# A change to a kernel

A Trainium2 kernel in Tile. Each change is traced through the code before it is run; then its result is given, and at the end why.

## The inputs

From the reference program:

~~~python
D_MODEL = 1024
BATCH = 1
SEQ = 1024
DEPTH = 2
CTX_LEN = 256
GRID_W = 64
N_EVEN = (DEPTH + 1) // 2
N_ODD = DEPTH // 2
NORM_EPS = 1e-6
F32 = jnp.float32
LRU_WIDTH = D_MODEL
LRU_HEADS = 8
LRU_HEAD_DIM = LRU_WIDTH // LRU_HEADS
LRU_CONV = 4
LRU_C = 8.0
S5_WIDTH = D_MODEL // 2
S5_GROUP = 16
S5_GROUPS = S5_WIDTH // S5_GROUP
S5_STATE = 64
S5_DT_MIN = 1e-3
S5_DT_MAX = 1e-1
EVEN_SPLITS = (LRU_WIDTH, 2 * LRU_WIDTH, 2 * LRU_WIDTH + S5_WIDTH)
EVEN_IN = 2 * LRU_WIDTH + 2 * S5_WIDTH
EVEN_MIX = LRU_WIDTH + S5_WIDTH
MLA_HEADS = 8
MLA_Q_RANK = 384
MLA_KV_RANK = 256
MLA_NOPE = 128
MLA_ROPE = 64
MLA_V = 128
MLA_WIDTH = MLA_HEADS * MLA_V
MLA_SPLITS = (MLA_Q_RANK, MLA_Q_RANK + MLA_KV_RANK, MLA_Q_RANK + MLA_KV_RANK + MLA_ROPE)
MLA_IN = MLA_Q_RANK + MLA_KV_RANK + MLA_ROPE + MLA_WIDTH
MLA_SCALE = 1.0 / math.sqrt(MLA_NOPE + MLA_ROPE)
ROPE_AXIS = MLA_ROPE // 2
ROPE_BASE = 10000.0
Q_BLOCK = 128
kernel_name = 'hybrid_rglru_s5_mla_prefix_dit'
~~~

The reference program's inputs, by name, type and shape:

~~~text
x: float32 [1, 1024, 1024]
c: float32 [1, 1024]
ctx: float32 [1, 256, 1024]
c_ctx: float32 [1024]
norm_g: float32 [2, 1024]
mod_w: float32 [2, 1024, 3072]
mod_b: float32 [2, 3072]
ev_w_in: float32 [1, 1024, 3072]
lru_conv_w: float32 [1, 4, 1024]
lru_conv_b: float32 [1, 1024]
lru_wr: float32 [1, 2, 8, 128, 128]
lru_br: float32 [1, 2, 1024]
lru_wi: float32 [1, 2, 8, 128, 128]
lru_bi: float32 [1, 2, 1024]
lru_lam: float32 [1, 2, 1024]
s5_lam_re: float32 [1, 2, 32, 64]
s5_lam_im: float32 [1, 2, 32, 64]
s5_log_dt: float32 [1, 2, 32, 64]
s5_b_re: float32 [1, 2, 32, 64, 16]
s5_b_im: float32 [1, 2, 32, 64, 16]
s5_c_re: float32 [1, 2, 32, 16, 64]
s5_c_im: float32 [1, 2, 32, 16, 64]
s5_d: float32 [1, 32, 16]
s5_glu_w: float32 [1, 512, 512]
s5_glu_b: float32 [1, 512]
ev_w_out: float32 [1, 1536, 1024]
mla_w_in: float32 [1, 1024, 1728]
mla_q_norm: float32 [1, 384]
mla_w_uq: float32 [1, 384, 1536]
mla_kv_norm: float32 [1, 256]
mla_w_ukv: float32 [1, 256, 2048]
mla_w_out: float32 [1, 1024, 1024]
final_g: float32 [1024]
~~~

## The kernel

This version passes the check below. Parts that the changes do not touch are left out, as marked.

~~~python
import math
from contextlib import ExitStack
import numpy as np
import concourse.bass as bass
import concourse.tile as tile
from concourse import mybir
F32 = mybir.dt.float32
F32R = mybir.dt.float32r
AF = mybir.ActivationFunctionType
ALU = mybir.AluOpType
PSUM = bass.MemoryType.PSUM
DRAM = bass.MemoryType.DRAM
NCTX, NLAT, NT = 256, 1024, 1280
BLK = ((0, 256), (256, 512), (768, 512))
SEG = ((0, 256, 1), (256, 1024, 0))
CH, NCH = 8, 160
EXT = NCH + 32
MAGIC = 1.5 * 2.0 ** 23
TWO_PI = float(np.float32(6.283185))
ONE_PI = TWO_PI / 2
INV_2PI = 1.0 / (2.0 * math.pi)
C1 = 6.28125
C2 = float(np.float32(np.round((2 * math.pi - C1) * 2 ** 21) / 2 ** 21))
C3 = 2 * math.pi - C1 - C2
EPS = 1e-6
SCALE = 1.0 / math.sqrt(192.0)
def shape_constants():
    ident = np.eye(128, dtype=np.float32)
# ... lines 29 to 56 left out
ROPE_ORDER = np.concatenate([np.arange(0, 16), np.arange(32, 48), np.arange(16, 32), np.arange(48, 64)])
# ... lines 58 to 61 left out
    def chan(a):
        return a.reshape(*a.shape[:-1], -1, 128)
    def wtiles(w, n=128):
        k, m = w.shape
        return w.reshape(k // 128, 128, m // n, n).transpose(2, 1, 0, 3)
    def states(a):
        return a[0].transpose(0, 2, 1).reshape(128, 32)
# ... lines 69 to 104 left out
class Kernel:
    def __init__(self, ctx, tc, t):
        self.tc, self.nc, self.t = tc, tc.nc, t
        self.const = ctx.enter_context(tc.tile_pool(name="const", bufs=1))
        self.dram = ctx.enter_context(tc.tile_pool(name="dram", bufs=1, space=DRAM))
        self.n = 0
    def pool(self, name, side="left", space=None):
        kw = {"space": space} if space else {"side": side}
        return self.tc.alloc_tile_pool(name=name, bufs=1, **kw)
    def tl(self, pool, shape, tag, bufs, dtype=F32):
        self.n += 1
        return pool.tile(shape, dtype, name=f"{tag}_{self.n}", tag=tag, bufs=bufs)
    def big(self, shape=(128, NT), dtype=F32, name="b"):
        self.n += 1
        return self.slots.tile(list(shape), dtype, name=f"{name}_{self.n}", tag="big", bufs=self.nslots)
    def far(self, shape=(128, NT), dtype=F32, name="f"):
        self.n += 1
        return self.rslots.tile(list(shape), dtype, name=f"{name}_{self.n}", tag="far", bufs=16)
    def bank(self, shape, tag, bufs):
        return self.tl(self.ps, shape, tag, bufs)
    def split(self, raw, pool, tag, bufs, shape):
        nc = self.nc
        self.n += 1
        hi = pool.tile(shape, F32R, name=f"{tag}_hi_{self.n}", tag=tag + "h", bufs=bufs)
        nc.scalar.copy(hi, raw)
        lo = pool.tile(shape, F32R, name=f"{tag}_lo_{self.n}", tag=tag + "l", bufs=bufs)
        nc.vector.tensor_sub(lo, raw, hi.bitcast(F32))
        return hi, lo
    def weights(self, src, k, n=128):
        nc = self.nc
        self.n += 1
        raw = self.wp.tile([128, k, n], F32, name=f"wraw_{self.n}", tag="wraw", bufs=2)
        nc.sync.dma_start(raw, src)
        return self.split(raw, self.wp, "w", 2, [128, k, n])
    def mm3(self, out, w, x, start, stop):
        mm = self.nc.tensor.matmul
        mm(out, w[0], x[0], start=start, stop=False)
        mm(out, w[0], x[1], start=False, stop=False)
        mm(out, w[1], x[0], start=False, stop=stop)
    def load_const(self):
        nc, t = self.nc, self.t
        def ld(name):
            a = self.const.tile(list(t[name].shape), F32, name=f"c_{name}", tag=f"c_{name}")
            nc.sync.dma_start(a, t[name])
            return a
# ... lines 150 to 153 left out
        self.ident = ld("ident")
        self.lru, self.dmask, self.s5d = ld("lru"), ld("dmask"), ld("s5d")
        c = self.const
        self.ones = c.tile([128, 128], F32, name="ones")
        nc.vector.memset(self.ones, 1.0)
        self.eps = c.tile([128, 1], F32, name="eps")
        nc.vector.memset(self.eps, EPS)
        self.half_pi = c.tile([128, 1], F32, name="half_pi")
        nc.vector.memset(self.half_pi, math.pi / 2)
        self.cs = c.tile([128, 8, 32], F32, name="cs")
        nc.vector.memset(self.cs, 0.0)
        nc.scalar.activation(self.cs[:, :, 0:2], self.cT, AF.Silu)
    def modulate(self, parts, out):
        nc, t = self.nc, self.t
        pm = self.bank([128, 512], "s5", 2)
# ... lines 169 to 178 left out
        pt = self.bank([128, 4, 4, 32], "s5", 2)
# ... lines 180 to 186 left out
    def norm_scale(self, mod_sc, layer):
        g = self.gains[:, 8 * layer:8 * layer + 8]
        for i in range(2):
            self.nc.vector.scalar_tensor_tensor(mod_sc[:, i], mod_sc[:, i], 1.0, g, ALU.add, ALU.mult)
    def rstd_from(self, banks, out, n, off=0):
        nc = self.nc
        for ps, s, z in banks:
            nc.scalar.activation(out[:, s:s + z], ps[:, 0:z], AF.Sqrt, bias=self.eps, scale=1.0 / n)
        nc.vector.reciprocal(out, out)
    def s5_setup(self):
        nc, t, c, sp = self.nc, self.t, self.const, self.sp
        tt, ts, stt = nc.vector.tensor_tensor, nc.vector.tensor_scalar, nc.vector.scalar_tensor_tensor
        LR, LI, LD = self.s5p[:, 0], self.s5p[:, 1], self.s5p[:, 2]
        sm = sp.tile([128, 12, 32], F32, name="s5small")
        dt, lr, th, n_, u, den, nr, fr, fi, x1, x2 = (sm[:, i] for i in range(11))
        self.s5_rho = c.tile([128, 32], F32, name="s5rho")
        self.s5_u8 = c.tile([128, 32], F32, name="s5u8")
# ... lines 204 to 212 left out
        NP = 19
        v = sp.tile([128, 32, NP], F32, name="s5v")
        w = sp.tile([128, 32, NP], F32, name="s5w")
# ... lines 216 to 221 left out
        sn = sp.tile([128, 32, NP], F32, name="s5sin")
        hs = sp.tile([128, 32, NP], F32, name="s5half")
        nc.scalar.activation(sn, v, AF.Sin, scale=TWO_PI)
        nc.scalar.activation(hs, v, AF.Sin, scale=ONE_PI)
# ... lines 226 to 247 left out
        bcp = sp.tile([128, 2, 32, 16], F32, name="s5b")
        nc.sync.dma_start(bcp, t["s5bc"][:, 0:2])
        ccp = sp.tile([128, 2, 32, 16], F32, name="s5c")
        nc.sync.dma_start(ccp, t["s5bc"][:, 2:4])
        bb = sp.tile([128, 2, 33, 16], F32, name="s5bb")
        nc.vector.memset(bb[:, :, 32], 0.0)
        tmp = sp.tile([128, 2, 32, 16], F32, name="s5tmp", tag="pad", bufs=2)
# ... lines 255 to 262 left out
        for k in range(2):
            p = sp.tile([128, 32, 32], F32, name=f"s5pad{k}", tag="pad", bufs=2)
# ... lines 265 to 268 left out
        scr = self.dram.tile([16, 128, 5, 2, 128], F32, name="s5scr")
# ... lines 270 to 273 left out
        for ch in range(4):
            g0 = 8 * ch
            gs = slice(g0, g0 + 8)
            for k in range(2):
                V = self.big([128, 8, 8, 16], name="s5V")
# ... lines 279 to 283 left out
                for q in range(2):
# ... lines 285 to 287 left out
                    st = sp.tile([128, 4, 128], F32, name=f"s5st{ch}{k}{q}", tag="st", bufs=2)
# ... lines 289 to 293 left out
            for k in range(2):
                C = self.big([128, 8, 9, 16], name="s5C")
# ... lines 296 to 307 left out
            for q in range(2):
                pk = self.bank([128, 144], "g", 3)
                for g4 in range(4):
                    g = g0 + 4 * q + g4
                    o = pk[32 * g4:32 * g4 + 32]
                    for k in range(2):
                        C = Cs[k][:, 4 * q + g4].rearrange("p m h -> p (m h)")
                        nc.tensor.matmul(o[:, 16:144], pads[k][:, g], C[:, 16:144], start=(k == 0), stop=(k == 1))
                    for k in range(2):
                        both = bb[:, k, g:g + 2].rearrange("p g h -> p (g h)")
                        nc.tensor.matmul(o[:, 0:16], both, Cs[k][:, 4 * q + g4, 0], start=(k == 0), stop=(k == 1))
                Q = 2 * ch + q
                nc.scalar.copy(Kt[:, Q], pk)
                stt(Kt[:, Q, 0:16], self.dmask, self.s5d[:, Q:Q + 1], Kt[:, Q, 0:16], ALU.mult, ALU.add)
        dst = scr[:, :, 4].rearrange("(q b) p g n -> p q b g n", b=2)
# ... lines 323 to 328 left out
    def norm0(self):
        nc, t = self.nc, self.t
        self.sh0 = self.const.tile([128, 2, 8], F32, name="sh0")
        self.sc0 = self.const.tile([128, 2, 8], F32, name="sc0")
# ... lines 333 to 338 left out
        self.norm_scale(self.sc0, 0)
        st = [self.bank([128, z], "g", 3) for _, z in BLK]
        for kt in range(8):
            sq = self.big([128, NT], name="sq")
            nc.scalar.activation(sq, xt[kt], AF.Square)
            for (s, z), p in zip(BLK, st):
                nc.tensor.matmul(p, self.ones, sq[:, s:s + z], start=(kt == 0), stop=(kt == 7))
        rstd = self.big([128, NT], name="rstd0")
        self.rstd_from([(p, s, z) for (s, z), p in zip(BLK, st)], rstd, 1024)
        self.n0 = []
        for kt in range(8):
            x = xt[kt]
            hi = self.far(dtype=F32R, name="n0hi")
            lo = self.far(dtype=F32R, name="n0lo")
            for s, z, i in SEG:
                e = slice(s, s + z)
                nc.vector.scalar_tensor_tensor(x[:, e], x[:, e], self.sc0[:, i, kt:kt + 1], rstd[:, e], ALU.mult, ALU.mult)
                sh = self.sh0[:, i, kt:kt + 1]
                nc.scalar.activation(hi[:, e], x[:, e], AF.Identity, bias=sh)
                nc.vector.scalar_tensor_tensor(lo[:, e], x[:, e], sh, hi.bitcast(F32)[:, e], ALU.add, ALU.subtract)
            self.n0.append((hi, lo))
    def w_in(self, nt, evac, tag="mm"):
        w = self.weights(self.t["w_in"][nt], 8)
        for s, z in BLK:
            p = self.bank([128, z], tag, 3)
            for kt in range(8):
                self.mm3(p, (w[0][:, kt], w[1][:, kt]), tuple(a[:, s:s + z] for a in self.n0[kt]), kt == 0, kt == 7)
            evac(p, s, z)
    def ub(self, i):
        nc = self.nc
        u = self.big([128, CH, NCH], name="uT")
        def evac(p, s, z):
            nc.scalar.copy(u[:, :, s // CH:(s + z) // CH], p.rearrange("p (c j) -> p j c", j=CH))
        self.w_in(16 + i, evac, "mm" if i % 2 == 0 else "g")
        nc.gpsimd.dma_start(self.udr[128 * i:128 * i + 128], u)
    def lru_prep(self):
        nc = self.nc
        lam = self.lru[:, :, 5:7]
        sp = self.const.tile([128, 4, 8, 2], F32, name="lrusp")
        e, s, s2, q = (sp[:, i] for i in range(4))
        tt, ts, stt = nc.vector.tensor_tensor, nc.vector.tensor_scalar, nc.vector.scalar_tensor_tensor
        nc.scalar.activation(e, lam, AF.Abs)
        nc.scalar.activation(e, e, AF.Exp, scale=-1.0)
        ts(s, e, 2.0, None, ALU.add)
        nc.vector.reciprocal(s, s)
        tt(s, s, e, ALU.mult)
        tt(s2, s, s, ALU.mult)
# ... lines 386 to 392 left out
        self.lru_s = self.const.tile([128, 2, 8, 2], F32, name="lrus")
        ts(self.lru_s[:, 0], q, -8.0, None, ALU.mult)
        ts(self.lru_s[:, 1], q, 4.0, None, ALU.mult)
    def head_in(self, h):
# ... lines 397 to 400 left out
        def evac(p, s, z):
            nc.scalar.copy(x[:, s:s + z], p)
            nc.scalar.activation(u[:, s:s + z], p, AF.Identity, bias=cw(4), scale=cw(2))
        self.w_in(h, evac)
        stt = nc.vector.scalar_tensor_tensor
        for s, z, _ in SEG:
# ... lines 407 to 409 left out
        uh = self.big([128, NT], F32R, name="uh")
        nc.scalar.copy(uh, u)
        ul = self.big([128, NT], F32R, name="ul")
        nc.vector.tensor_sub(ul, u, uh.bitcast(F32))
        sg = self.big([128, NT], name="sg")
        def evac_g(p, s, z):
            nc.scalar.activation(sg[:, s:s + z], p, AF.Silu)
        self.w_in(8 + h, evac_g)
        return u, (uh, ul), sg
    def head_mix(self, h, u, us, sg):
        nc = self.nc
        stt, scan = nc.vector.scalar_tensor_tensor, nc.vector.tensor_tensor_scan
        ri = []
        for d in range(2):
            raw = self.tl(self.sp, [128, 2, 128], "gwraw", 3)
            nc.sync.dma_start(raw, self.t["gate_w"][h, :, 2 * d:2 * d + 2])
            gw = self.split(raw, self.sp, "gw", 3, [128, 2, 128])
            r = self.big([128, NT], name="r")
            i = self.big([128, NT], name="i")
            for q, o in ((0, r), (1, i)):
                for s, z in BLK:
                    p = self.bank([128, z], "g", 3)
                    self.mm3(p, (gw[0][:, q], gw[1][:, q]), tuple(a[:, s:s + z] for a in us), True, True)
                    k = 7 + 2 * d + q
                    nc.scalar.activation(o[:, s:s + z], p, AF.Sigmoid, bias=self.lru[:, h, k:k + 1])
            ri.append((r, i))
        ab = []
        for d in range(2):
            r, i = ri[d]
            a = self.big([128, NT], name="a")
            nc.scalar.activation(a, r, AF.Exp, scale=self.lru_s[:, 0, h, d:d + 1])
            nc.scalar.activation(r, r, AF.Tanh, scale=self.lru_s[:, 1, h, d:d + 1])
            ab.append(a)
        for d in range(2):
# ... lines 444 to 460 left out
    def s5_batch(self, b):
        nc, sp = self.nc, self.sp
        tt, ts, scan = nc.vector.tensor_tensor, nc.vector.tensor_scalar, nc.vector.tensor_tensor_scan
        def tl(shape, tag, bufs=1):
            return sp.tile(shape, F32, name=f"{tag}_{b}", tag=tag, bufs=bufs)
        w = tl([128, 5, 2, 128], "s5wt", 2)
        nc.sync.dma_start(w, self.s5scr[b])
        U = tl([128, 2, NCH], "U", 2)
        for g in range(2):
            c0 = (2 * b + g) * 16
            nc.sync.dma_start(U[:, g], self.udr[c0:c0 + 16].rearrange("h j c -> j h c"))
        v = tl([128, 2, NCH], "v")
        cos = tl([128, 2, NCH], "cos")
        sn = tl([128, 2, 2, NCH], "sin")
        gs = slice(2 * b, 2 * b + 2)
        tt(v, self.s5_u8[:, gs].unsqueeze(2).to_broadcast([128, 2, NCH]),
           self.tau.unsqueeze(1).to_broadcast([128, 2, NCH]), ALU.mult)
        ts(cos, v, MAGIC, -MAGIC, ALU.add, ALU.add)
        tt(v, v, cos, ALU.subtract)
        nc.scalar.activation(sn[:, 0], v, AF.Sin, scale=TWO_PI)
        nc.scalar.activation(sn[:, 1], v, AF.Sin, scale=-TWO_PI)
        nc.scalar.activation(cos, v, AF.Abs)
        nc.scalar.activation(cos, cos, AF.Sin, scale=-TWO_PI, bias=self.half_pi)
        rho = tl([128, 2, 2, EXT], "rho")
        for g in range(2):
            nc.scalar.activation(rho[:, :, g], self.mask.unsqueeze(1).to_broadcast([128, 2, EXT]), AF.Copy,
                                 scale=self.s5_rho[:, 2 * b + g:2 * b + g + 1])
        cosb = cos.unsqueeze(1).to_broadcast([128, 2, 2, NCH])
        S = tl([128, 2, 2, NCH], "S")
        for g in range(2):
            p = self.bank([128, 2, NCH], "s5", 2)
            for k in range(2):
                nc.tensor.matmul(p[:, k], w[:, k, g], U[:, g], start=True, stop=True)
            nc.scalar.copy(S[:, :, g], p)
        t2 = tl([128, 2, 2, NCH], "t2")
        G = tl([128, 2, 2, EXT], "G")
        tt(t2, sn, S[:, ::-1], ALU.mult)
        tt(S, S, cosb, ALU.mult)
        tt(G[:, :, :, 0:NCH], S, t2, ALU.add)
        nc.scalar.copy(G[:, :, :, NCH:EXT], G[:, :, :, 0:32])
        H = tl([128, 4 * EXT + 2], "H")
        fl = lambda a: a.rearrange("p k g c -> p (k g c)")
# ... lines 503 to 506 left out
        nc.gpsimd.memset(Hv[64:128, :, :, EXT - 1:EXT], 0.0)
        nc.scalar.copy(Hv[64:128, :, :, 0:32], Hv[64:128, :, :, NCH:EXT])
        Hn = Hv[:, :, :, 0:NCH]
        tt(t2, sn[:, ::-1], Hn[:, ::-1], ALU.mult)
        R = tl([128, 2, 2, NCH], "S")
        tt(R, Hn, cosb, ALU.mult)
        tt(R, R, t2, ALU.add)
        p = self.bank([128, 2, NCH], "s5", 2)
        for g in range(2):
            nc.tensor.matmul(p[:, g], w[:, 4, g], U[:, g], start=True, stop=False)
            nc.tensor.matmul(p[:, g], w[:, 2, g], R[:, 0, g], start=False, stop=False)
            nc.tensor.matmul(p[:, g], w[:, 3, g], R[:, 1, g], start=False, stop=True)
        y = tl([128, 2, NCH], "y")
        nc.scalar.copy(y, p)
        for g in range(2):
            c0 = (2 * b + g) * 16
            nc.gpsimd.dma_start(self.ydr[c0:c0 + 16].rearrange("h j c -> j h c"), y[:, g])
    def s5_gate(self):
        nc = self.nc
        sgb = []
        for i in range(4):
            s_ = self.big([128, CH, NCH], name="sgb")
            def evac(p, s, z, s_=s_):
                nc.scalar.activation(s_[:, :, s // CH:(s + z) // CH], p.rearrange("p (c j) -> p j c", j=CH), AF.Silu)
            self.w_in(20 + i, evac)
            sgb.append(s_)
        return sgb
    def s5_out(self, sgb):
        nc = self.nc
        ys = []
        for i in range(4):
# ... lines 538 to 540 left out
            yh = self.big([128, NT], F32R, name="yh")
            nc.scalar.copy(yh, y)
            yl = self.big([128, NT], F32R, name="yl")
            nc.vector.tensor_sub(yl, y, yh.bitcast(F32))
            ys.append((y, yh, yl))
        for i in range(4):
            w = self.weights(self.t["glu_w"][i], 4)
            g = self.big([128, NT], name="glu")
            for s, z in BLK:
                p = self.bank([128, z], "g", 3)
                for kt in range(4):
                    self.mm3(p, (w[0][:, kt], w[1][:, kt]), (ys[kt][1][:, s:s + z], ys[kt][2][:, s:s + z]), kt == 0, kt == 3)
                nc.scalar.activation(g[:, s:s + z], p, AF.Sigmoid, bias=self.gains[:, 29 + i:30 + i])
            nc.vector.tensor_mul(g, g, ys[i][0])
            m = self.big([128, NT], name="mixb")
            nc.vector.tensor_mul(m.rearrange("p (c j) -> p j c", j=CH), g.rearrange("p (j c) -> p j c", j=CH), sgb[i])
            self.mix[8 + i] = self.split_big(m)
    def split_big(self, m, width=NT, alloc=None):
        nc, alloc = self.nc, alloc or self.big
        hi = alloc([128, width], F32R, name="hi")
        nc.scalar.copy(hi, m)
        lo = alloc([128, width], F32R, name="lo")
        nc.vector.tensor_sub(lo, m, hi.bitcast(F32))
        return hi, lo
    def layer0(self):
        nc, tc = self.nc, self.tc
        self.udr = self.dram.tile([512, CH, NCH], F32, name="udr")
        self.ydr = self.dram.tile([512, CH, NCH], F32, name="ydr")
        self.mixdr = self.dram.tile([8, 128, NT], F32, name="mixdr")
        self.x1dr = self.dram.tile([8, 128, NT], F32, name="x1dr")
        self.slots, self.nslots = self.pool("L"), 11
# ... lines 572 to 579 left out
        for i in range(4):
            self.ub(i)
        prev = None
        for h in range(8):
            cur = self.head_in(h)
            if prev is not None:
                self.head_mix(h - 1, *prev)
            self.s5_batch(2 * h)
            self.s5_batch(2 * h + 1)
            prev = cur
        self.head_mix(7, *prev)
        self.sp.release()
        self.slots.release()
        self.slots, self.nslots = self.pool("B"), 19
# ... lines 594 to 603 left out
        self.gt0, self.sh1, self.sc1, self.gt1 = (k.tile([128, 2, 8], F32, name=n) for n in ("gt0", "sh1", "sc1", "gt1"))
# ... lines 605 to 608 left out
    def out0(self):
# ... lines 610 to 612 left out
        for dt in range(8):
            ws = [self.weights(self.t["w_out"][dt, :, 6 * i:6 * i + 6], 6) for i in range(2)]
            xr = self.big([128, NT], name="xr")
            nc.sync.dma_start(xr, self.t["xT"][dt])
            for (s, z), i in zip(BLK, (1, 0, 0)):
                p = self.bank([128, z], "mm", 3)
                for n, kt in enumerate(order):
                    w = ws[kt // 6]
                    self.mm3(p, (w[0][:, kt % 6], w[1][:, kt % 6]), tuple(a[:, s:s + z] for a in self.mix[kt]), n == 0, n == 11)
                nc.vector.scalar_tensor_tensor(xr[:, s:s + z], p, self.gt0[:, i, dt:dt + 1], xr[:, s:s + z], ALU.mult, ALU.add)
            nc.gpsimd.dma_start(self.x1dr[dt], xr)
# ... lines 624 to 630 left out
        banks = []
        for s, z in BLK:
            p = self.bank([128, z], "g", 3)
            nc.tensor.matmul(p, self.ones, acc[:, s:s + z], start=True, stop=True)
            banks.append((p, s, z))
        self.rstd_from(banks, self.rstd1, 1024)
    def norm1(self):
        nc = self.nc
        self.n1 = []
        for dt in range(8):
            al = self.big if dt < 3 else self.far
            hi = al([128, NT + 2], F32R, name="n1hi")
            lo = al([128, NT + 2], F32R, name="n1lo")
            x = self.big([128, NT + 2], name="n1x")
            nc.sync.dma_start(x[:, 0:256], self.x1dr[dt, :, 0:256])
            nc.sync.dma_start(x[:, 258:], self.x1dr[dt, :, 256:])
            nc.vector.tensor_copy(x[:, 256:258], self.sh1[:, ::-1, dt])
            nc.scalar.copy(hi[:, 256:258], x[:, 256:258])
            nc.vector.tensor_sub(lo[:, 256:258], x[:, 256:258], hi.bitcast(F32)[:, 256:258])
            for s, z, i in ((0, 256, 1), (258, NLAT, 0)):
                e = slice(s, s + z)
                sc = self.sc1[:, i, dt:dt + 1]
                nc.scalar.activation(hi[:, e], x[:, e], AF.Copy, scale=sc)
                nc.vector.scalar_tensor_tensor(lo[:, e], x[:, e], sc, hi.bitcast(F32)[:, e], ALU.mult, ALU.subtract)
            self.n1.append((hi, lo))
    def proj1(self, nt, lat):
        nc = self.nc
        w = self.weights(self.t["mla_in"][nt], 8)
        n = NLAT if lat else NT
        o = self.big([128, n], name="pr")
        bias = self.wp.tile([128, 2], F32, name=f"bias{nt}", tag="bias", bufs=4)
        off = NCTX if lat else 0
        if lat:
            blocks = [(256 + 342 * i, 342) for i in range(3)]
        else:
            blocks = [(0, 258), (258, 512), (770, 512)]
        for s, z in blocks:
            p = self.bank([128, z], "mm", 3)
            for kt in range(8):
                self.mm3(p, (w[0][:, kt], w[1][:, kt]), tuple(a[:, s:s + z] for a in self.n1[kt]), kt == 0, kt == 7)
            if s <= 256 < s + z:
                nc.vector.tensor_copy(bias, p[:, 256 - s:258 - s])
            for a, b in ((s, min(s + z, 256)), (max(s, 258), s + z)):
                if a < b:
                    t0 = a - (2 if a >= 258 else 0)
                    nc.vector.tensor_mul(o[:, t0 - off:t0 - off + b - a], p[:, a - s:b - s], self.rstd1[:, t0:t0 + b - a])
        return o, bias
    def low_rank(self, nts, lat, g0):
        nc = self.nc
        n = NLAT if lat else NT
        segs = ((0, NLAT, 1),) if lat else ((0, NCTX, 0), (NCTX, NLAT, 1))
        blocks = ((0, 512), (512, 512)) if lat else BLK
        os = []
        banks = [self.bank([128, z], "g", 3) for _, z in blocks]
        for m, nt in enumerate(nts):
            o, bias = self.proj1(nt, lat)
            sq = self.big([128, n], name="sq")
            for s, z, i in segs:
                nc.vector.tensor_scalar(o[:, s:s + z], o[:, s:s + z], bias[:, i:i + 1], None, ALU.add)
            nc.scalar.activation(sq, o, AF.Square)
            for (s, z), p in zip(blocks, banks):
                nc.tensor.matmul(p, self.ones, sq[:, s:s + z], start=(m == 0), stop=(m == len(nts) - 1))
            os.append(o)
        r = self.big([128, n], name="rq")
        self.rstd_from([(p, s, z) for (s, z), p in zip(blocks, banks)], r, 128 * len(nts))
        res = []
        for m, o in enumerate(os):
            nc.vector.scalar_tensor_tensor(o, o, self.gains[:, g0 + m:g0 + m + 1], r, ALU.mult, ALU.mult)
            res.append(self.split_big(o, n, self.far if lat else self.big))
        return res
    def rope(self, dst, src, s):
        nc = self.nc
        sw = self.big([128, NLAT], name="sw")
        nc.vector.stream_shuffle(sw, src[:, s:s + NLAT], [(i + 16) % 32 for i in range(32)])
        nc.vector.tensor_mul(sw, sw, self.rope_t[1])
        nc.vector.tensor_mul(dst[:, s:s + NLAT], src[:, s:s + NLAT], self.rope_t[0])
        nc.vector.tensor_add(dst[:, s:s + NLAT], dst[:, s:s + NLAT], sw)
    def layer1(self):
# ... lines 709 to 715 left out
        self.gdr = self.dram.tile([8, 128, NLAT], F32, name="gdr")
        kr, bias = self.proj1(0, False)
        for s, z, i in ((0, NCTX, 0), (NCTX, NLAT, 1)):
            nc.vector.tensor_scalar(kr[:, s:s + z], kr[:, s:s + z], bias[:, i:i + 1], None, ALU.add)
        self.rope(kr, kr, NCTX)
        self.kr = self.split_big(kr)
        self.ckv = self.low_rank((1, 2), False, 27)
        self.cq = self.low_rank((3, 4, 5), True, 24)
        for h in range(8):
            g, bias = self.proj1(6 + h, True)
            nc.scalar.activation(g, g, AF.Silu, bias=bias[:, 1:2])
            nc.gpsimd.dma_start(self.gdr[h], g)
        self.queries()
    def make_q(self, nt):
        w = self.weights(self.t["w_uq"][nt], 3)
        for s in (0, 512):
            p = self.bank([128, 512], "mm", 3)
            for kt in range(3):
                self.mm3(p, (w[0][:, kt], w[1][:, kt]), tuple(a[:, s:s + 512] for a in self.cq[kt]), kt == 0, kt == 2)
            yield slice(s, s + 512), p
    def queries(self):
        nc = self.nc
        self.qdr = self.dram.tile([8, 128, 2, NLAT], F32R, name="qdr")
        self.qrdr = self.dram.tile([8, 128, NLAT], F32R, name="qrdr")
        for pr in range(4):
            q = self.big([128, NLAT], name="qr")
            for e, p in self.make_q(8 + pr):
                nc.scalar.copy(q[:, e], p)
            self.rope(q, q, 0)
            hi, lo = self.split_big(q, NLAT)
            for r in range(2):
                d = self.qrdr[2 * pr + r]
                own, other = slice(64 * r, 64 * r + 64), slice(64 - 64 * r, 128 - 64 * r)
                nc.gpsimd.dma_start(d[own], hi[own])
                nc.gpsimd.dma_start(d[other], lo[own])
            for h in (2 * pr, 2 * pr + 1):
                qh, ql = self.big([128, NLAT], F32R, name="qh"), self.big([128, NLAT], F32R, name="ql")
                for e, p in self.make_q(h):
                    nc.scalar.copy(qh[:, e], p)
                    nc.vector.tensor_sub(ql[:, e], p, qh.bitcast(F32)[:, e])
                nc.gpsimd.dma_start(self.qdr[h, :, 0], qh)
                nc.gpsimd.dma_start(self.qdr[h, :, 1], ql)
    def load_q(self, h):
        nc = self.nc
        q = []
        for i in range(2):
            q.append(self.tl(self.at, [128, NLAT], "q", 4, F32R))
            nc.gpsimd.dma_start(q[i], self.qdr[h, :, i])
        qr = self.tl(self.at, [128, NLAT], "qr", 2, F32R)
        nc.gpsimd.dma_start(qr, self.qrdr[h])
        sg = self.big([128, NLAT], name="sgl")
        nc.sync.dma_start(sg, self.gdr[h])
        return q, qr, sg
    def make_v(self, pr, res):
        nc = self.nc
        w = self.weights(self.t["w_uv"][pr], 2, 256)
        def piece(t):
            p = self.bank([128, 256], "pt", 2)
            for kt in range(2):
                x = tuple(a[:, 128 * t:128 * t + 128] for a in self.ckv[kt])
                self.mm3(p, x, (w[0][:, kt], w[1][:, kt]), kt == 0, kt == 1)
            v = self.tl(self.at, [128, 2, 256], "v", 20, F32R)
            nc.scalar.copy(v[:, 0], p)
            nc.vector.tensor_sub(v[:, 1], p, v.bitcast(F32)[:, 0])
            res[t] = (v[:, 0], v[:, 1])
        return [lambda t=t: piece(t) for t in range(10)]
    def make_k(self, h):
        nc = self.nc
        w = self.weights(self.t["w_uk"][h], 2)
        kh, kl = self.big(dtype=F32R, name="kh"), self.big(dtype=F32R, name="kl")
        def piece(s, z):
            p = self.bank([128, z], "pt", 2)
            for kt in range(2):
                self.mm3(p, (w[0][:, kt], w[1][:, kt]), tuple(a[:, s:s + z] for a in self.ckv[kt]), kt == 0, kt == 1)
            nc.scalar.copy(kh[:, s:s + z], p)
            nc.vector.tensor_sub(kl[:, s:s + z], p, kh.bitcast(F32)[:, s:s + z])
        return (kh, kl), [lambda b=b: piece(*b) for b in BLK]
    def attention(self):
        nc = self.nc
        self.rslots.release()
        self.at = self.pool("at", "right")
        self.odr = self.dram.tile([8, 128, NLAT], F32, name="odr")
        SS = self.tl(self.ps, [128, 2560], "S", 1)
        place = ((0, (256, 512, 0), (768, 512, 512), (0, 256, 1024)), (1280, (256, 512, 256), (768, 512, 768), (0, 256, 0)))
        units = [(h, p) for h in range(8) for p in range(NLAT // 256)]
        st = {}
        mm = nc.tensor.matmul
        def score_part(u, e, n, sm):
            h, p_ = u
            k, q, qr, _, _ = st[h]
            hb = 64 * (h % 2)
            base, *parts = place[e]
            s, z, off = parts[n]
            c0 = 256 * p_ + 128 * e
            qs, ks = slice(c0, c0 + 128), slice(s, s + z)
            d = SS[:, base + off:base + off + z]
            mm(d, q[0][:, qs], k[0][:, ks], start=True, stop=False)
            mm(d, q[0][:, qs], k[1][:, ks], start=False, stop=False)
            mm(d, q[1][:, qs], k[0][:, ks], start=False, stop=False)
            mm(d, qr[:, qs], self.kr[0][:, ks], start=False, stop=False)
            mm(d, qr[hb:hb + 64, qs], self.kr[1][hb:hb + 64, ks], start=False, stop=True)
            nc.vector.reduce_max(sm[:, n:n + 1], d, axis=mybir.AxisListType.X)
        def softmax(e, sm):
            base, *parts = place[e]
            nc.vector.reduce_max(sm[:, 3:4], sm[:, 0:3], axis=mybir.AxisListType.X)
            nc.vector.tensor_scalar(sm[:, 4:5], sm[:, 3:4], -SCALE, None, ALU.mult)
            P = self.big(name="P")
            nc.scalar.activation(P, SS[:, base:base + 1280], AF.Exp, bias=sm[:, 4:5], scale=SCALE, accum_out=sm[:, 5:6])
            nc.vector.reciprocal(sm[:, 6:7], sm[:, 5:6])
            nc.vector.tensor_scalar(P, P, sm[:, 6:7], None, ALU.mult)
            return P, parts
        def flip(sc, t2):
            pt = self.bank([128, 2, 2, 128], "pt", 2)
            for i in range(2):
                for e in range(2):
                    key = 128 * (2 * t2 + i)
                    P, parts = sc[e]
                    off = next(o_ + key - s for s, z, o_ in parts if s <= key < s + z)
                    nc.tensor.transpose(pt[:, i, e], P[:, off:off + 128], self.ident)
            ph = self.tl(self.at, [128, 2, 256], "ph", 3, F32R)
            pl = self.tl(self.at, [128, 2, 256], "pl", 3, F32R)
            ptv = pt.rearrange("p i e q -> p i (e q)")
            nc.scalar.copy(ph, ptv)
            nc.vector.tensor_sub(pl, ptv, ph.bitcast(F32))
            return ph, pl
        def weigh(u, pv, t2, pp, vs):
            h = u[0]
            for i in range(2):
                t = 2 * t2 + i
                vv = tuple(a[:, 128 * (h % 2):128 * (h % 2) + 128] for a in vs[h // 2][t])
                self.mm3(pv, vv, (pp[0][:, i], pp[1][:, i]), t == 0, t == 9)
        def finish(u, pv):
            h, p_ = u
            _, _, _, sg, o = st[h]
            cs = slice(256 * p_, 256 * p_ + 256)
            nc.vector.tensor_mul(o[:, cs], pv, sg[:, cs])
            if p_ == 3:
                nc.gpsimd.dma_start(self.odr[h], o)
        with self.tc.manual_schedule():
            extra = []
            def fill(n=1):
                for _ in range(n):
                    if extra:
                        extra.pop(0)()
            vs = {0: [None] * 10}
            for f in self.make_v(0, vs[0]):
                f()
            st[0] = self.load_q(0)
            kk, fs = self.make_k(0)
            for f in fs:
                f()
            st[0] = (kk, *st[0], self.big([128, NLAT], name="oh"))
            prev = None
            for n in range(len(units) + 1):
                u = units[n] if n < len(units) else None
                if u and u[0] < 7:
                    h = u[0] + 1
                    if u[1] == 0:
                        nq = self.load_q(h)
                        if h % 2 == 0:
                            vs[h // 2] = [None] * 10
                            vfs = self.make_v(h // 2, vs[h // 2])
                    if u[1] == 1:
                        nk, fs = self.make_k(h)
                        extra += fs
                        st[h] = (nk, *nq, self.big([128, NLAT], name="oh"))
                    if h % 2 == 0:
                        extra += vfs[:3]
                        vfs = vfs[3:]
                if u:
                    sm = [self.tl(self.at, [128, 8], "sm", 6) for _ in range(2)]
                    score_part(u, 0, 0, sm[0])
                    score_part(u, 0, 1, sm[0])
                if prev:
                    pu, sc, late = prev
                    if late:
                        late()
                    fill()
                    pv = self.bank([128, 256], "pv", 1)
                    pp = {0: flip(sc, 0)}
                    pp[1] = flip(sc, 1)
                if u:
                    score_part(u, 0, 2, sm[0])
                    P0 = softmax(0, sm[0])
                if prev:
                    weigh(pu, pv, 0, pp[0], vs)
                    pp[2] = flip(sc, 2)
                if u:
                    score_part(u, 1, 0, sm[1])
                if prev:
                    weigh(pu, pv, 1, pp[1], vs)
                    pp[3] = flip(sc, 3)
                fill()
                if u:
                    score_part(u, 1, 1, sm[1])
                if prev:
                    weigh(pu, pv, 2, pp[2], vs)
                    pp[4] = flip(sc, 4)
                if u:
                    score_part(u, 1, 2, sm[1])
                    P1 = softmax(1, sm[1])
                if prev:
                    weigh(pu, pv, 3, pp[3], vs)
                fill()
                if prev:
                    def late_(pu=pu, pv=pv, x=pp[4]):
                        weigh(pu, pv, 4, x, vs)
                        finish(pu, pv)
                    if not u:
                        late_()
                else:
                    late_ = None
                if u:
                    prev = (u, (P0, P1), late_)
        self.at.release()
    def out1(self):
        nc = self.nc
        self.rslots = self.pool("D", "right")
        os = []
        for h in range(8):
            o = self.big([128, NLAT], name="o")
            nc.sync.dma_start(o, self.odr[h])
            os.append(self.split_big(o, NLAT, self.far))
        xs = []
        st = [self.bank([128, 512], "g", 3) for _ in range(2)]
        for dt in range(8):
            w = self.weights(self.t["w_o"][dt], 8)
            x = self.big([128, NLAT], name="x1")
            nc.sync.dma_start(x, self.x1dr[dt, :, NCTX:])
            sq = self.big([128, NLAT], name="sq2")
            for b in range(2):
                s = 512 * b
                p = self.bank([128, 512], "mm", 3)
                for kt in range(8):
                    self.mm3(p, (w[0][:, kt], w[1][:, kt]), tuple(a[:, s:s + 512] for a in os[kt]), kt == 0, kt == 7)
                nc.vector.scalar_tensor_tensor(x[:, s:s + 512], p, self.gt1[:, 0, dt:dt + 1], x[:, s:s + 512], ALU.mult, ALU.add)
                nc.scalar.activation(sq[:, s:s + 512], x[:, s:s + 512], AF.Square)
                nc.tensor.matmul(st[b], self.ones, sq[:, s:s + 512], start=(dt == 0), stop=(dt == 7))
            xs.append(x)
        r = self.big([128, NLAT], name="rf")
        for b in range(2):
            s = 512 * b
            nc.scalar.activation(r[:, s:s + 512], st[b], AF.Sqrt, bias=self.eps, scale=1.0 / 1024)
            nc.vector.reciprocal(r[:, s:s + 512], r[:, s:s + 512])
            for dt in range(8):
                x = xs[dt]
                nc.vector.scalar_tensor_tensor(x[:, s:s + 512], x[:, s:s + 512], self.gains[:, 16 + dt:17 + dt], r[:, s:s + 512], ALU.mult, ALU.mult)
                nc.sync.dma_start(self.t["out"][dt, :, s:s + 512], x[:, s:s + 512])
        self.slots.release()
        self.rslots.release()
        self.wp.release()
def program(tc, t, upto=None):
    with ExitStack() as ctx:
        k = Kernel(ctx, tc, t)
        for phase in ((k.load_const, k.layer0, k.layer1), (k.attention,), (k.out1,)):
            with tc.tile_pool(name="ps", bufs=1, space=PSUM) as k.ps:
                for step in phase:
                    step()
def kernel(**inputs):
    import concourse.bacc as bacc
    from concourse.bass_utils import run_bass_kernel_spmd
    arrays = lay_out(**{k: np.asarray(v) for k, v in inputs.items()})
    nc = bacc.Bacc("TRN2", target_bir_lowering=False, num_devices=1)
    t = {k: nc.dram_tensor(f"in_{k}", a.shape, F32, kind="ExternalInput").ap() for k, a in arrays.items()}
    t["out"] = nc.dram_tensor("out_xT", (8, 128, NLAT), F32, kind="ExternalOutput").ap()
    with tile.TileContext(nc) as tc:
        program(tc, t)
    r = run_bass_kernel_spmd(nc, [{f"in_{k}": a for k, a in arrays.items()}], core_ids=[0])
    return np.ascontiguousarray(r.results[0]["out_xT"].reshape(1024, NLAT).T)[None]
~~~

## The check

Each version is built for the chip and then run in the instruction-level simulator with its race detector on. The run must end, and the outputs must be finite and agree with the reference within bounds. A version can fail by a data race, a semaphore race, a deadlock, NaN or inf, wrong values, a read of memory that it has not written, or a refusal by the build. The simulator fills memory that was never written with NaN and refuses most reads of bytes that still belong to an earlier tile. Tile gives a tile its slot at its first write; tiles of one tag take their slots in the order in which the code first writes them, while other ready work may be reordered; a deadlock over slots is found when the kernel is built.

## Change 1, to the kernel above

~~~diff
--- before.py
+++ after.py
@@ -795,55 +795,68 @@
         self.rslots.release()
         self.at = self.pool("at", "right")
         self.odr = self.dram.tile([8, 128, NLAT], F32, name="odr")
-        SS = self.tl(self.ps, [128, 2560], "S", 1)
-        place = ((0, (256, 512, 0), (768, 512, 512), (0, 256, 1024)), (1280, (256, 512, 256), (768, 512, 768), (0, 256, 0)))
         units = [(h, p) for h in range(8) for p in range(NLAT // 256)]
         st = {}
         mm = nc.tensor.matmul
-        def score_part(u, e, n, sm):
+        def products(u, e, d, s, z):
             h, p_ = u
             k, q, qr, _, _ = st[h]
             hb = 64 * (h % 2)
-            base, *parts = place[e]
-            s, z, off = parts[n]
             c0 = 256 * p_ + 128 * e
             qs, ks = slice(c0, c0 + 128), slice(s, s + z)
-            d = SS[:, base + off:base + off + z]
             mm(d, q[0][:, qs], k[0][:, ks], start=True, stop=False)
             mm(d, q[0][:, qs], k[1][:, ks], start=False, stop=False)
             mm(d, q[1][:, qs], k[0][:, ks], start=False, stop=False)
             mm(d, qr[:, qs], self.kr[0][:, ks], start=False, stop=False)
             mm(d, qr[hb:hb + 64, qs], self.kr[1][hb:hb + 64, ks], start=False, stop=True)
-            nc.vector.reduce_max(sm[:, n:n + 1], d, axis=mybir.AxisListType.X)
-        def softmax(e, sm):
-            base, *parts = place[e]
-            nc.vector.reduce_max(sm[:, 3:4], sm[:, 0:3], axis=mybir.AxisListType.X)
-            nc.vector.tensor_scalar(sm[:, 4:5], sm[:, 3:4], -SCALE, None, ALU.mult)
-            P = self.big(name="P")
-            nc.scalar.activation(P, SS[:, base:base + 1280], AF.Exp, bias=sm[:, 4:5], scale=SCALE, accum_out=sm[:, 5:6])
-            nc.vector.reciprocal(sm[:, 6:7], sm[:, 5:6])
-            nc.vector.tensor_scalar(P, P, sm[:, 6:7], None, ALU.mult)
-            return P, parts
-        def flip(sc, t2):
-            pt = self.bank([128, 2, 2, 128], "pt", 2)
-            for i in range(2):
-                for e in range(2):
-                    key = 128 * (2 * t2 + i)
-                    P, parts = sc[e]
-                    off = next(o_ + key - s for s, z, o_ in parts if s <= key < s + z)
-                    nc.tensor.transpose(pt[:, i, e], P[:, off:off + 128], self.ident)
-            ph = self.tl(self.at, [128, 2, 256], "ph", 3, F32R)
-            pl = self.tl(self.at, [128, 2, 256], "pl", 3, F32R)
-            ptv = pt.rearrange("p i e q -> p i (e q)")
-            nc.scalar.copy(ph, ptv)
-            nc.vector.tensor_sub(pl, ptv, ph.bitcast(F32))
-            return ph, pl
-        def weigh(u, pv, t2, pp, vs):
+        class Rows:
+            def __init__(r, u, e):
+                r.u, r.e = u, e
+                r.sm = self.tl(self.at, [128, 12], "sm", 6)
+                r.S = [None] * 3
+            def lat(r, n):
+                r.S[n] = self.bank([128, 512], "S", 4)
+                products(r.u, r.e, r.S[n], BLK[n][0], 512)
+            def top(r, n):
+                nc.vector.reduce_max(r.sm[:, n:n + 1], r.S[n], axis=mybir.AxisListType.X)
+            def exps(r):
+                sm = r.sm
+                nc.vector.reduce_max(sm[:, 3:4], sm[:, 0:3], axis=mybir.AxisListType.X)
+                nc.vector.tensor_scalar(sm[:, 4:5], sm[:, 3:4], -SCALE, None, ALU.mult)
+                r.P = self.big(name="P")
+                for n, (s, z) in enumerate(BLK):
+                    nc.scalar.activation(r.P[:, s:s + z], r.S[n], AF.Exp, bias=sm[:, 4:5], scale=SCALE,
+                                         accum_out=sm[:, 5 + n:6 + n])
+            def normalise(r):
+                sm = r.sm
+                nc.vector.reduce_sum(sm[:, 8:9], sm[:, 5:8], axis=mybir.AxisListType.X)
+                nc.vector.reciprocal(sm[:, 9:10], sm[:, 8:9])
+                nc.vector.tensor_scalar(r.P, r.P, sm[:, 9:10], None, ALU.mult)
+        def ctx_scores(rows):
+            c = self.bank([128, 2, 256], "Sc", 1)
+            for r in rows:
+                r.S[0] = c[:, r.e]
+                products(r.u, r.e, r.S[0], 0, 256)
+        class Flip:
+            def __init__(f, rows, t2):
+                f.t2 = t2
+                f.pt = self.bank([128, 2, 2, 128], "pt", 2)
+                for i in range(2):
+                    for r in rows:
+                        key = 128 * (2 * t2 + i)
+                        nc.tensor.transpose(f.pt[:, i, r.e], r.P[:, key:key + 128], self.ident)
+                f.ptv = f.pt.rearrange("p i e q -> p i (e q)")
+                f.hi = self.tl(self.at, [128, 2, 256], "ph", 3, F32R)
+                f.lo = self.tl(self.at, [128, 2, 256], "pl", 3, F32R)
+                nc.scalar.copy(f.hi, f.ptv)
+            def rest(f):
+                nc.vector.tensor_sub(f.lo, f.ptv, f.hi.bitcast(F32))
+        def weigh(u, pv, f):
             h = u[0]
             for i in range(2):
-                t = 2 * t2 + i
+                t = 2 * f.t2 + i
                 vv = tuple(a[:, 128 * (h % 2):128 * (h % 2) + 128] for a in vs[h // 2][t])
-                self.mm3(pv, vv, (pp[0][:, i], pp[1][:, i]), t == 0, t == 9)
+                self.mm3(pv, vv, (f.hi[:, i], f.lo[:, i]), f.t2 + i == 0, t == 9)
         def finish(u, pv):
             h, p_ = u
             _, _, _, sg, o = st[h]
@@ -869,64 +882,77 @@
             for n in range(len(units) + 1):
                 u = units[n] if n < len(units) else None
                 if u and u[0] < 7:
-                    h = u[0] + 1
+                    h, nxt = u[0] + 1, u[0] // 2 + 1
                     if u[1] == 0:
                         nq = self.load_q(h)
-                        if h % 2 == 0:
-                            vs[h // 2] = [None] * 10
-                            vfs = self.make_v(h // 2, vs[h // 2])
-                    if u[1] == 1:
                         nk, fs = self.make_k(h)
+                        st[h] = (nk, *nq, self.big([128, NLAT], name="oh"))
+                        if nxt < 4:
+                            if nxt not in vs:
+                                vs[nxt] = [None] * 10
+                                vfs = self.make_v(nxt, vs[nxt])
+                            fs = fs + vfs[:5]
+                            vfs = vfs[5:]
                         extra += fs
-                        st[h] = (nk, *nq, self.big([128, NLAT], name="oh"))
-                    if h % 2 == 0:
-                        extra += vfs[:3]
-                        vfs = vfs[3:]
                 if u:
-                    sm = [self.tl(self.at, [128, 8], "sm", 6) for _ in range(2)]
-                    score_part(u, 0, 0, sm[0])
-                    score_part(u, 0, 1, sm[0])
+                    r0, r1 = Rows(u, 0), Rows(u, 1)
+                    r0.lat(1)
+                    r0.lat(2)
+                    r0.top(1)
                 if prev:
-                    pu, sc, late = prev
+                    pu, rows, late = prev
+                    rows[1].normalise()
                     if late:
                         late()
-                    fill()
-                    pv = self.bank([128, 256], "pv", 1)
-                    pp = {0: flip(sc, 0)}
-                    pp[1] = flip(sc, 1)
-                if u:
-                    score_part(u, 0, 2, sm[0])
-                    P0 = softmax(0, sm[0])
-                if prev:
-                    weigh(pu, pv, 0, pp[0], vs)
-                    pp[2] = flip(sc, 2)
-                if u:
-                    score_part(u, 1, 0, sm[1])
-                if prev:
-                    weigh(pu, pv, 1, pp[1], vs)
-                    pp[3] = flip(sc, 3)
                 fill()
                 if u:
-                    score_part(u, 1, 1, sm[1])
+                    r0.top(2)
+                    ctx_scores((r0, r1))
                 if prev:
-                    weigh(pu, pv, 2, pp[2], vs)
-                    pp[4] = flip(sc, 4)
+                    pv = self.bank([128, 256], "pv", 1)
+                    f0 = Flip(rows, 0)
+                    f1 = Flip(rows, 1)
                 if u:
-                    score_part(u, 1, 2, sm[1])
-                    P1 = softmax(1, sm[1])
+                    r0.top(0)
+                    r1.top(0)
+                    r0.exps()
                 if prev:
-                    weigh(pu, pv, 3, pp[3], vs)
+                    f0.rest()
+                    f1.rest()
+                if u:
+                    r1.lat(1)
+                if prev:
+                    weigh(pu, pv, f0)
+                    f2 = Flip(rows, 2)
+                if u:
+                    r1.top(1)
+                if prev:
+                    f2.rest()
+                if u:
+                    r1.lat(2)
+                if prev:
+                    weigh(pu, pv, f1)
+                    f3 = Flip(rows, 3)
+                if u:
+                    r0.normalise()
+                    r1.top(2)
+                    r1.exps()
                 fill()
                 if prev:
-                    def late_(pu=pu, pv=pv, x=pp[4]):
-                        weigh(pu, pv, 4, x, vs)
+                    f3.rest()
+                    weigh(pu, pv, f2)
+                    f4 = Flip(rows, 4)
+                    f4.rest()
+                    weigh(pu, pv, f3)
+                    def late_(pu=pu, pv=pv, x=f4):
+                        weigh(pu, pv, x)
                         finish(pu, pv)
                     if not u:
                         late_()
                 else:
                     late_ = None
                 if u:
-                    prev = (u, (P0, P1), late_)
+                    prev = (u, (r0, r1), late_)
         self.at.release()
     def out1(self):
         nc = self.nc
~~~

### Trace

1. The diff, hunk by hunk.
 - Score storage: `SS` of [128, 2560] and `place` go. `products` now takes its destination `d`.
 - `Rows` adds tag "S" (4 buffers of [128, 512] in PSUM), `sm` of width 12 under tag "sm" (6 buffers), and `P` in key order under "big".
 - `ctx_scores` adds tag "Sc" (1 buffer, [128, 2, 256]) for keys 0 to 255 of both row sets.
 - `Flip` divides `flip` into the transposes with the `hi` copy, and `rest` with the `lo` subtraction. `weigh` takes the `Flip`.
 - Loop: `make_k` and five pieces of `make_v` are queued at `u[1] == 0`. There are two `fill()` calls per trip, and normalisation is deferred.

2. PSUM space. "S" takes 4 banks of 2 KiB, "Sc" one (2×256×4 = 2048 bytes), "pt" two and "pv" one. That is 8 of 8. `program` opens a fresh `k.ps` for the attention phase, so "mm", "g" and "s5" are not in it. The total fits exactly.

3. SBUF. `sm` grows from 32 to 48 bytes, six times. The "at" pool holds q 16 KiB, qr 8, v 40, ph 6 and pl 6, about 76 KiB. It replaces `rslots`, whose 16 "far" slots of 1282×4 bytes take about 80 KiB on the same side. The growth is covered.

4. Does every score get its keys once? `BLK` is (0,256), (256,512), (768,512). `r.lat(1)` and `r.lat(2)` pass `BLK[n][0], 512`; `ctx_scores` passes `0, 256`. `exps` writes `r.P[:, s:s + z]` from `r.S[n]` with widths 256, 512 and 512, so `P` is in key order. `Flip` reads `r.P[:, key:key + 128]`; the last key is 128×9 = 1152, ending at 1280. Shapes and order agree.

5. Are the columns of `sm` written before they are read? r0 runs top(1), top(2), top(0); r1 runs top(0), top(1), top(2). Each set is complete before `sm[:, 0:3]` is reduced. Columns 5 to 7 come from the three `accum_out` writes, 8 from `reduce_sum`, 9 from `reciprocal`. r0 normalises in its own trip after its exps. r1 normalises at the next trip's `rows[1].normalise()`, before `Flip(rows, 0)`. Two `sm` per trip, living at most into the next trip, need four of six slots.

6. Two accumulation groups in the "Sc" bank. Does the second `start=True` harm the first? `ctx_scores` runs the five matmuls of r0 through `stop=True`, then r1. The Trainium skill's PSUM page says that the first matmul's flag clears bits over the bank, not data. r0 never accumulates again, so its columns stay whole.

7. Can two engines read the "Sc" bank at once? The PSUM page counts even a read against a read as a collision. VectorE reads `c` in `r0.top(0)` and `r1.top(0)`, both emitted before `r0.exps()`. The first Exp needs `sm[:, 4:5]`, which VectorE produces behind both tops. The later read of `c[:, 1]` by `r1.exps()` has no VectorE neighbour on that bank. In `Flip`, `rest` needs `f.hi`, so it follows the ScalarE copy. VectorE's written order together with the data dependencies orders all of these.

8. "S" slots. Trip n takes r0.1, r0.2, r1.1, r1.2. Trip n+1's `r0.lat(1)` wants r0.1's slot, whose last reader is `r0.exps()` in trip n. `r1.lat(1)` likewise wants r1.1's, read by `r1.exps()` of trip n. "Sc" has one slot; its last reader is `r1.exps()` of trip n, before `ctx_scores` of trip n+1. No wait points forward.

9. "pt", two slots, with pieces mixed in. A piece at the first `fill()` comes after the previous `f4.rest()`, so both slots are spent. f0 and f1 hold both until `f0.rest()` and `f1.rest()`, which precede `Flip(rows, 2)`. f3 comes after `f2.rest()`. The second `fill()` falls between f3 and `f3.rest()`: f3 holds one slot and the piece takes the other. f4 comes after `f3.rest()`. It never needs a third bank.

10. "ph"/"pl", three slots. f2 follows `late()`, which weighs the previous f4, and `weigh(pu, pv, f0)`. f3 follows the weighing of f1, f4 that of f2. The next f0 and f1 follow the weighing of f3. At most three are live. `lo` tiles are first written in the order f0 to f4.

11. Does `weigh` start its group properly? `f.t2 + i == 0` is true only for t2 = 0, i = 0, which is t = 0; `t == 9` is t2 = 4, i = 1. One start and one stop per `pv`. The next `pv` is first written after `late()` has run `finish`, the last reader of the old one.

12. Are the K and V pieces ready? Trip 0 queues K(1)'s three pieces and V(1) pieces 0 to 4, eight in all; four trips of two fills take eight. Trip 4 queues K(2) and V(1) pieces 5 to 9, drained by trip 7. Head 1 scores at trip 4, and K(1) ends at trip 1. Head 2 first weighs V(1) at trip 9. Head 6 queues only K(7), since `nxt` is 4. Trip 32 finds `extra` empty. No `None` entry is reached.

13. V slots, 20. V(2) reuses V(0). At trip 8 the two fills are K pieces; at trip 9 the first is K's third and the second is V(2) piece 0. The last use of V(0) is unit 7's f4, weighed by `late()` at the start of trip 9, ahead of both fills. V(3) repeats this at trip 17.

14. Weight slots, two. V(1)'s weights stay live from trip 0 to 7. K(2) at trip 4 needs K(1)'s slot, free after trip 1. At trip 8 both are free for K(3) and V(2). The raw tiles die at the split.

15. "big" slots, 19 as last printed. Suspicion: earlier K raises the peak. At trip 4: `kr` 2, `ckv` 4, gates of heads 0, 1 and 2 make 3, `oh` of head 0 makes 1, K(1) and K(2) make 4, `P` of units 3 and 4 make 4. That is 18. Head 1's `oh` is first written at trip 6, after `finish` of unit 3 in trip 5. Lines 709 to 715 of `layer1` are left out; nothing printed shows another lasting "big" tile. One slot remains.

16. Names and operands. `Rows` and `Flip` methods reach `self`, `nc` and `products` as closures, since the instance is named `r` or `f`. `st[h]` still unpacks to five. The VectorE subtraction has one PSUM input. The q reload at `u[1] == 0` reuses head h−2's tiles, already scored.

17. Weighing. No fault was met on any schedule traced. The riskiest new access is the earlier write of K(h) into "big", with 18 of 19 live. It is closed by the late first write of `oh` and by `late()` finishing unit (h−2, 3) in the next trip. The shared "Sc" bank is next, closed by `r1.top(0)` preceding `r0.exps()`. The forecast is a pass.

Verdict before the run: it passes the check (chance of passing: 87 in 100).

### Result

The version passed the check.

## Why change 1 passed

A near version deadlocked:

~~~text
DeadlockException: Deadlock detected!
Tile v_1186_9472 (needed by I-9473, InstTensorCopy from kernel.py::778) is waiting for a slot of tag 'v' of pool 'at' (bufs=20); all of that tag's slots are held by v_1024_8644, v_1044_8745, v_1062_8819, v_1090_8977, v_1118_9134, v_1146_9291, v_1166_9392, v_909_8068, v_911_8078, v_913_8088, v_915_8098, v_917_8108, v_919_8118, v_921_8128, v_923_8138, v_925_8148, v_927_8158, v_956_8250, v_968_8330, v_996_8487.
Tile pt_1192_9496 (needed by I-9497, InstMatmult from kernel.py::847) is waiting for a slot of tag 'pt' of pool 'ps' (bufs=2); all of that tag's slots are held by pt_1185_9465, pt_1189_9488.
[cut]
~~~

From that version to this one:

~~~diff
--- before.py
+++ after.py
@@ -892,5 +892,5 @@
                                 vs[nxt] = [None] * 10
                                 vfs = self.make_v(nxt, vs[nxt])
-                            fs = [x for p2 in zip(vfs[0:3], fs) for x in p2] + vfs[3:5]
+                            fs = fs + vfs[:5]
                             vfs = vfs[5:]
                         extra += fs
~~~

The `v` tag has 20 slots, and `V(0)` and `V(1)` fill them. At trip 8 `make_v` starts `V(2)`, while unit 7, the last reader of `V(0)`, is still to be weighed: `f0` to `f3` later in that trip, and `f4` by `late()` in trip 9.

`fs = fs + vfs[:5]` queues three K pieces first. They take both fills of trip 8 and the first of trip 9. `V(2)` piece 0 therefore comes after unit 7's weighing, `late()` included.

The near line, `zip(vfs[0:3], fs)`, puts `V(2)` piece 0 in trip 8's first fill. The message fits: `v_1186` waits while all 20 slots are held. `pt_1185` is that piece's bank, and counting `self.n` (`Sc` 1187, `pv` 1188, `f0` 1189 to 1191) makes `pt_1189` `f0`'s bank and `pt_1192` `f1`'s.

The copy into `v_1186` needs a `V(0)` slot, which is freed by `weigh(pu, pv, f0)`. That needs `f0.hi`, whose ScalarE copy is written after the blocked one. The loop stands in `with self.tc.manual_schedule():`, so ScalarE issues its instructions in the order in which the code writes them. The message is cut, so this ScalarE link is likely. `f1`'s transposes wait behind it for a bank.

The deciding rule, from code and message: under `manual_schedule`, a piece may not wait for a slot whose last reader needs work written later behind it on the same engine.

On a chip. No chip run of this version is shown, and a pass in the simulator leaves that open.

The trace in hindsight. The forecast was right. Step 13 decided it: with 20 `v` slots, trip 8 fills twice with K pieces and `V(2)` piece 0 comes in trip 9's second fill, after `late()`; the recount agrees.

Step 17 says "The riskiest new access is the earlier write of K(h)". The near run shows otherwise: changing only the order of `fs` deadlocks on `v` and `pt`.

Step 9 covered the banks, but did not tie a first-fill piece's bank to its `v` slot. Step 15 rested partly on left-out lines of `layer1`; its 18 of 19 recounts, and the pass settles that "big" does not deadlock.

To carry over. When a change queues producer pieces ahead of the work that frees their slots, find the trip in which the tag is full and check that the last reader of the oldest tile is written before the new piece.
